# A change to a kernel

A Trainium2 kernel in Tile. Each change is traced through the code before it is run; then its result is given, and at the end why.

## The inputs

From the reference program:

~~~python
D_MODEL = 1024
BATCH = 1
SEQ = 256
DEPTH = 2
CHUNK = 64
N_MEM = 256
ROPE_THETA = 10000.0
LN_EPS = 1e-5
POOL_GROUPS = 4
POOL_GROUP_DIM = 128
POOL_WINDOWS = (2, 4, 8, 16)
POOL_WIDTH = POOL_GROUPS * POOL_GROUP_DIM
ATT_HEADS = 8
ATT_HEAD_DIM = 64
ATT_WIDTH = ATT_HEADS * ATT_HEAD_DIM
IDX_HEADS = 8
IDX_HEAD_DIM = 64
TOPK_MAX = 256
Q_BLOCK = 128
MEM_HEADS = 4
MEM_HEAD_DIM = 128
MEM_WIDTH = MEM_HEADS * MEM_HEAD_DIM
N_BRANCH = 3
BRANCH_WIDTH = 512
IN_WIDTHS = (POOL_WIDTH, ATT_WIDTH, ATT_WIDTH, ATT_WIDTH, IDX_HEADS * IDX_HEAD_DIM,
             IDX_HEAD_DIM, IDX_HEADS, MEM_WIDTH, N_BRANCH * D_MODEL)
D_IN = sum(IN_WIDTHS)
N_EXPERTS = 16
N_GROUPS = 4
EXPERTS_PER_GROUP = N_EXPERTS // N_GROUPS
TOP_K_EXPERTS = 2
GROUP_SCORE_TOPK = 2
D_EXPERT = 512
MOE_BLOCK = 128
DN_ALPHA = (2 * DEPTH) ** 0.25
DN_BETA = (8 * DEPTH) ** -0.25
kernel_name = 'hybrid_pool_dsa_mem_moe_deepnorm'
_drawn_inputs = setup_inputs
def setup_inputs(seed: int = 0) -> dict:
    key = jax.random.key(seed)
    ks = jax.random.split(key, 20)
    f32 = jnp.float32
    nrm = lambda k, shape, scale: jax.random.normal(k, shape, f32) * scale
    return {
        'x': nrm(ks[0], (BATCH, SEQ, D_MODEL), 1.0),
        'mem': nrm(ks[1], (BATCH, N_MEM, D_MODEL), 1.0),
        'positions': jnp.broadcast_to(jnp.arange(SEQ, dtype=jnp.int32)[None], (BATCH, SEQ)),
        'w_in': nrm(ks[2], (DEPTH, D_MODEL, D_IN), D_MODEL ** -0.5),
        'b_in': nrm(ks[3], (DEPTH, D_IN), 0.02),
        'pool_w': nrm(ks[4], (DEPTH, POOL_GROUPS, POOL_GROUP_DIM, POOL_GROUP_DIM), POOL_GROUP_DIM ** -0.5),
        'pool_scale': 1.0 + nrm(ks[5], (DEPTH, POOL_WIDTH), 0.02),
        'w_mem_kv': nrm(ks[6], (DEPTH, D_MODEL, 2 * MEM_WIDTH), D_MODEL ** -0.5),
        'w_br': nrm(ks[7], (DEPTH, N_BRANCH, BRANCH_WIDTH, D_MODEL), DN_BETA * BRANCH_WIDTH ** -0.5),
        'w_out': nrm(ks[8], (DEPTH, D_MODEL, D_MODEL), DN_BETA * D_MODEL ** -0.5),
        'ln1_g': 1.0 + nrm(ks[9], (DEPTH, D_MODEL), 0.02),
        'ln1_b': nrm(ks[10], (DEPTH, D_MODEL), 0.02),
        'w_router': nrm(ks[11], (D_MODEL, N_EXPERTS), D_MODEL ** -0.5),
        'router_bias': nrm(ks[12], (N_EXPERTS,), 0.01),
        'w1': nrm(ks[13], (DEPTH, N_EXPERTS, D_MODEL, D_EXPERT), D_MODEL ** -0.5),
        'w3': nrm(ks[14], (DEPTH, N_EXPERTS, D_MODEL, D_EXPERT), D_MODEL ** -0.5),
        'w2': nrm(ks[15], (DEPTH, N_EXPERTS, D_EXPERT, D_MODEL), DN_BETA * D_EXPERT ** -0.5),
        'ln2_g': 1.0 + nrm(ks[16], (DEPTH, D_MODEL), 0.02),
        'ln2_b': nrm(ks[17], (DEPTH, D_MODEL), 0.02),
    }
def setup_inputs(seed=0):
    import zlib
    import numpy as np
    out = dict(_drawn_inputs(seed))
    spreads = {}
    factors = {'b_in': 3.962, 'pool_scale': 6.046}
    for name, (base, spread) in spreads.items():
        noise = np.random.default_rng([zlib.crc32(name.encode()), seed]).standard_normal(out[name].shape)
        drawn = base * np.exp(spread * noise) if base else spread * noise
        out[name] = __import__('jax').numpy.asarray(drawn.astype(out[name].dtype))
    for name, factor in factors.items():
        out[name] = (out[name] * factor).astype(out[name].dtype)
    return out
~~~

## The kernel

This version passes the check below. Parts that the changes do not touch are left out, as marked.

~~~python
import math
from contextlib import ExitStack
import numpy as np
import concourse.bacc as _bacc
import concourse.bass as bass
import concourse.tile as tile
from concourse import mybir
from concourse.bass_utils import run_bass_kernel_spmd
F32 = mybir.dt.float32
F32R = mybir.dt.float32r
BF = mybir.dt.bfloat16
I32 = mybir.dt.int32
U32 = mybir.dt.uint32
AF = mybir.ActivationFunctionType
OP = mybir.AluOpType
AX = mybir.AxisListType
PSUM = bass.MemoryType.PSUM
D = 1024
T = 256
NL = 2
NE = 16
CAP = 64
ALPHA = float((2 * NL) ** 0.25)
EPS = 1e-5
WINDOWS = (2, 4, 8, 16)
LOOK = 2
BACK = 2.0
POLL = 2
GLIM = 2.6
VLIM = 1.0
TOL = 0.0
HOOK = None
C_ID, C_RK, C_FIX, C_I4, C_SGN, C_INVF, C_TRI, C_N = 0, 128, 192, 256, 260, 261, 262, 390
P_BC, P_PS, P_LN, P_RB, P_WR, P_N = 0, 90, 98, 162, 178, 306
B_IQ, B_Q, B_K, B_MQ, B_U, B_G, B_IKW, NB = 0, 4, 8, 12, 16, 20, 44, 45
class Clock:
    WAIT = 0.15
    def __init__(self):
        self.c = {e: 0.0 for e in "PVAG"}
        self.w, self.r, self.banks = {}, {}, {}
    @staticmethod
    def _key(a):
        ap = a.ap
        lo = a.offset % ap[0][0]
        return a.tensor.name, lo, lo + sum((c - 1) * st for st, c in ap[1:]) + 1
    @staticmethod
    def _size(a):
        n = 1
        for _, c in a.ap[1:]:
            n *= c
        return n
    def when(self, a):
        n, lo, hi = self._key(a)
        return max([t for l, h, t in self.w.get(n, ()) if l < hi and lo < h], default=0.0)
    def now(self, e):
        return max(self.c[e], self.c["P"])
    def alloc(self, tag, bufs, t):
        b = self.banks.setdefault(tag, [None] * bufs)
        old = b[-bufs]
        n = t.tensor.name
        b.append(n)
        self.w[n] = [(0, 1 << 20, self.r.get(old, 0.0))]
        return t
    def bank(self, tag, k):
        b = self.banks.get(tag)
        if b is None:
            return 0.0
        bufs = {"pj": 2, "at": 4, "tr": 2}[tag]
        return max(self.r.get(b[len(b) - bufs + i], 0.0) for i in range(k))
    def cost(self, e, outs, ins, kind):
        if e == "P":
            o = outs[0]
            if kind == "transpose":
                return 0.115
            four = str(ins[0].dtype).endswith("float32") and str(ins[1].dtype).endswith("float32")
            if four and o.start_partition() >= 64 and ins[0].shape[-1] <= 64:
                return 0.02
            return max(64, self._size(o)) * (4 if four else 1) / 2400.0
        n = max(self._size(a) for a in outs + ins)
        if e == "V":
            return 0.07 + 1.04e-3 * n
        if e == "A":
            return 0.12 + 0.83e-3 * n
        return 0.15 + 2.1e-3 * n
    def add(self, e, outs, ins, kind):
        t = self.c[e]
        for a in ins + outs:
            t = max(t, self.when(a) + self.WAIT)
        t += self.cost(e, outs, ins, kind)
        self.c[e] = t
        for a in ins:
            n = a.tensor.name
            self.r[n] = max(self.r.get(n, 0.0), t)
        for a in outs:
            n, lo, hi = self._key(a)
            self.w[n] = [x for x in self.w.get(n, ()) if not (lo <= x[0] and x[1] <= hi)] + [(lo, hi, t)]
class Engine:
    def __init__(self, eng, key, clock):
        self.eng, self.key, self.clock = eng, key, clock
    def __getattr__(self, kind):
        f = getattr(self.eng, kind)
        def call(*args, **kw):
            aps = [a for a in args if hasattr(a, "tensor")]
            outs = [kw[k] for k in ("out", "accum_out") if k in kw]
            if "out" not in kw:
                outs.insert(0, aps.pop(0))
            ins = aps + [v for k, v in kw.items() if k not in ("out", "accum_out") and hasattr(v, "tensor")]
            self.clock.add(self.key, outs, ins, kind)
            return f(*args, **kw)
        return call
def body(tc, out, xT, xtok, memT, pos, cst, par, pw, vb, lnr, wi, wik, wm, wb, wo, w1, w3, w2):
    nc = tc.nc
    ctx = ExitStack()
    clk = Clock()
    V, S, G, PE = (Engine(e, k, clk) for e, k in ((nc.vector, "V"), (nc.scalar, "A"), (nc.gpsimd, "G"), (nc.tensor, "P")))
    ctx.enter_context(tc.manual_schedule())
    cp = ctx.enter_context(tc.tile_pool(name="cp", bufs=1))
    slots = ctx.enter_context(tc.tile_pool(name="slots", bufs=1))
    spl = ctx.enter_context(tc.tile_pool(name="spl", bufs=1))
    sm = ctx.enter_context(tc.tile_pool(name="sm", bufs=2))
    ps = ctx.enter_context(tc.tile_pool(name="ps", bufs=2, space=PSUM))
    def pj(name):
        return clk.alloc("pj", 2, ps.tile([128, 512], F32, name=name, tag="pj", bufs=2))
    def at(name):
        return clk.alloc("at", 4, ps.tile([128, 512], F32, name=name, tag="at", bufs=4))
    def tr(name):
        return clk.alloc("tr", 2, ps.tile([128, 512], F32, name=name, tag="tr", bufs=2))
    NH = 20
    fl_ = [f"H{i}" for i in range(NH)]
    held = {}
    stream = []
    live = {}
    nxt = [0]
    limit = [0]
    def take(name, shape, dt=F32):
        assert fl_, (name, sorted(held))
        h = fl_.pop(0)
        held[name] = h
        return slots.tile(shape, dt, name=name, tag=h)
    def pump():
        while nxt[0] < len(stream) and fl_ and len(live) < limit[0]:
            key, shape, src = stream[nxt[0]]
            t = take("ck_" + "_".join(map(str, key)), shape)
            nc.sync.dma_start(t, src)
            live[key] = t
            nxt[0] += 1
    def free(*names):
        for n in names:
            fl_.append(held.pop(n))
        pump()
    def ring(n):
        limit[0] = n
        pump()
    def get(*key):
        return live[key]
    def done(*key):
        live.pop(key)
        free("ck_" + "_".join(map(str, key)))
    def plan(l):
        def add(key, src, c):
            stream.append(((l,) + key, [128, src.shape[-1] // c, c], src.rearrange("p (k c) -> p k c", c=c)))
        pos_ = {"iq": 0, "q": 1, "k": 2, "v": 3, "mq": 4, "u": 5}
        order = ("iq", "ikw", "mk", "mv", "q", "k", "v", "u", "mq") if l == 0 else (
            "mk", "mv", "iq", "ikw", "q", "k", "v", "u", "mq")
        for nm in order:
            if nm == "mk" and l:
                stream.insert(len(stream) - 12, ((l, "memraw", 0), [128, 8, 256], memT.rearrange("p (k c) -> p k c", c=256)))
            if nm == "ikw":
                add((nm, 0), wik[l], 72)
            else:
                for i in range(2):
                    add((nm, i), wm[l, 2 * (nm == "mv") + i] if nm in ("mk", "mv") else wi[l, 2 * pos_[nm] + i], 256)
        for i in range(12):
            add(("g", i), wi[l, 12 + i], 256)
        for i in range(8):
            add(("wb", i), wb[l, i], 128)
        for i in range(4):
            add(("wo", i), wo[l, i], 256)
        for j in range(NE // 2):
            for nm, w in (("w1", w1), ("w3", w3), ("w2", w2)):
                c = 1024 if nm == "w2" else 512
                for hh in range(2):
                    for e in (2 * j, 2 * j + 1):
                        add((nm, e, hh), w[l, e, :, 2048 * hh:2048 * hh + 2048], c)
    for l in range(NL):
        plan(l)
    C = cp.tile([128, C_N], F32, name="C")
    P = cp.tile([128, P_N], F32, name="P")
    xt = cp.tile([128, 2, D], F32, name="xt")
    ident = C[:, C_ID:C_ID + 128]
    wr = P[:, P_WR:P_WR + 128].rearrange("p (k e) -> p k e", e=16)
    tri = cp.tile([128, 128], BF, name="tri")
    ones = cp.tile([128, 128], BF, name="ones")
    onef = cp.tile([1, 128], F32, name="onef")
    half = cp.tile([128, 2], F32, name="half")
    gs8 = cp.tile([128, 2, 8], F32, name="gs8")
    cosT = cp.tile([128, T], F32, name="cosT")
    sinT = cp.tile([128, T], F32, name="sinT")
    def bc1(a, n):
        return a.rearrange("p (o k) -> p o k", o=1).broadcast_to([128, n, a.shape[-1]])
    def bcl(a, n):
        return a.rearrange("p (k o) -> p k o", o=1).broadcast_to([128, a.shape[-1], n])
    def bias(l, b):
        return P[:, P_BC + l * NB + b:P_BC + l * NB + b + 1]
    def ln_col(l, w, k):
        o = P_LN + (l * 4 + w) * 8 + k
        return P[:, o:o + 1]
    queue = []
    chains = []
    flags = {}
    def run_chains(force=False):
        moved = True
        while moved:
            moved = False
            if not force and max(clk.c["V"], clk.c["A"]) > clk.c["P"] + BACK:
                return
            for ch in list(chains):
                r = ch[1]
                if r is not None and not ((force and r[0]) or r[1]()):
                    continue
                try:
                    ch[1] = next(ch[0])
                except StopIteration:
                    chains.remove(ch)
                moved = True
                break
    def chain(g):
        chains.append([g, None])
    def flag(*names):
        return False, lambda: all(n in flags for n in names)
    def rdy(*aps, bank=None, n=1, e="P"):
        return True, lambda: (all(clk.when(a) + clk.WAIT <= clk.now(e) + (e != "P") * TOL for a in aps)
                              and (bank is None or clk.bank(bank, n) + clk.WAIT <= clk.now(e)))
    deferred = []
    def run_deferred():
        while deferred:
            deferred.pop(0)()
    def unit(view, a, b, fn):
        queue.append((split(view, a, b), fn))
        run_deferred()
        if len(queue) > LOOK:
            step()
    def step():
        (h, lo), fn = queue.pop(0)
        fn(h, lo)
        run_chains()
    def flush():
        while queue:
            run_deferred()
            step()
        run_deferred()
    def settle(upto=None):
        while chains and upto not in flags:
            n = len(chains), clk.c["P"]
            run_chains()
            if (len(chains), clk.c["P"]) == n:
                k = [c[1] for c in chains]
                run_chains(True)
                if k == [c[1] for c in chains]:
                    assert queue
                    flush()
    def split_x(raw, nm):
        hi = take(nm + "_h", [128, 8, 256], F32R)
        lo = take(nm + "_l", [128, 8, 256], F32R)
        for q in range(4):
            qs = slice(2 * q, 2 * q + 2)
            S.copy(hi[:, qs], raw[:, qs])
            V.tensor_tensor(lo[:, qs], raw[:, qs], hi[:, qs].bitcast(F32), op=OP.subtract)
        return hi, lo
    nsplit = [0]
    nmm = [0]
    def split(view, a, b):
        r = nsplit[0] % 3
        if r == 2:
            t = slots.tile([128, 2, 1024], F32R, name="wsp", tag=held["sp3"])
        else:
            t = spl.tile([128, 2, 1024], F32R, name="wsp", tag=f"sp{r}")
        hi = t[:, 0, 0:a * b].rearrange("p (a b) -> p a b", b=b)
        lo = t[:, 1, 0:a * b].rearrange("p (a b) -> p a b", b=b)
        S.copy(hi, view)
        nsplit[0] += 1
        fast = clk.c["G"] + 2.3 < clk.c["P"] + GLIM and clk.c["V"] > clk.c["P"] + VLIM
        (G if fast else V).tensor_tensor(lo, view, hi.bitcast(F32), op=OP.subtract)
        return hi, lo
    def mm3(p, ah, al, bh, bl, first, last):
        PE.matmul(p, ah, bh, start=first, stop=False)
        PE.matmul(p, ah, bl, start=False, stop=False)
        PE.matmul(p, al, bh, start=False, stop=last)
        nmm[0] += 1
        if not last and nmm[0] % POLL == 0:
            run_chains()
    def unit_cm(l, nm, i, c, x, evac, m=128, last=False):
        ck = get(l, nm, i)
        def fn(h, lo):
            p = pj(nm)[0:m, 0:256]
            for k in range(8):
                mm3(p, h[:, k], lo[:, k], x[0][:, k], x[1][:, k], k == 0, k == 7)
            evac(p)
        unit(ck[:, :, c * m:(c + 1) * m], 8, m, fn)
        if last:
            done(l, nm, i)
    def units_cm4(l, nm, x, evac):
        for i in range(2):
            for c in range(2):
                def ev(p, b=2 * i + c):
                    evac(b, p)
                    if b == 3:
                        flags[nm] = 1
                unit_cm(l, nm, i, c, x, ev, last=c == 1)
    def units_tm(l, nm, x, evac):
        for hf in range(2):
            ck = get(l, nm, hf)
            box = []
            for u in range(2):
                def fn(h, lo, u=u, hf=hf, box=box):
                    if u == 0:
                        box.extend((at if hf else pj)(nm) for _ in range(2))
                    for i in range(2):
                        for kk in range(4):
                            k = 4 * u + kk
                            xs = slice(i * 128, (i + 1) * 128)
                            mm3(box[i][:, 0:256], x[0][:, k, xs], x[1][:, k, xs], h[:, kk], lo[:, kk], k == 0, k == 7)
                    if u == 1:
                        for i in range(2):
                            evac(i, hf, box[i][:, 0:256])
                        if hf == 1:
                            flags[nm] = 1
                unit(ck[:, 4 * u:4 * u + 4, :], 4, 256, fn)
            done(l, nm, hf)
    def swaps(s, t):
        for a, b in ((0, 32), (32, 0), (64, 96), (96, 64)):
            if a < 64:
                S.copy(s[a:a + 32], t[b:b + 32])
            else:
                V.tensor_copy(s[a:a + 32], t[b:b + 32])
                yield
    def rotate(t, s, nb):
        G.tensor_tensor(s, s, bc1(sinT, nb), op=OP.mult)
        V.tensor_tensor(t, t, bc1(cosT, nb), op=OP.mult)
        yield rdy(s, e="V")
        V.tensor_tensor(t, t, s, op=OP.add)
    def rstd_of(mv):
        ve = sm.tile([128, 2], F32, name="ve", tag="ve")
        y = sm.tile([128, 2], F32, name="yn", tag="yn")
        z = sm.tile([128, 2], F32, name="zn", tag="zn")
        V.tensor_scalar(ve, mv[:, :, 1], EPS, None, op0=OP.add)
        G.tensor_tensor(y, ve, half[:, 0:2], op=OP.pow)
        V.tensor_tensor(z, y, y, op=OP.mult)
        V.tensor_tensor(z, z, ve, op=OP.mult)
        V.tensor_scalar(z, z, -0.5, 1.5, op0=OP.mult, op1=OP.add)
        V.tensor_tensor(y, y, z, op=OP.mult)
        return y
    def load_gb(l, w):
        gb = take("gb", [128, 2, D])
        o = (l * 4 + w) * D
        nc.gpsimd.dma_start(gb, bass.AP(tensor=lnr.tensor, offset=lnr.offset + o, ap=[[0, 128], [D, 2], [1, D]]))
        return gb
    def affine_pool(gb):
        for i in range(2):
            G.tensor_tensor(xt[:, i], xt[:, i], gb[:, 0], op=OP.mult)
            G.tensor_tensor(xt[:, i], xt[:, i], gb[:, 1], op=OP.add)
        free("gb")
    def row_pairs(nm, lhs, rhs, i):
        K = 128 * (i + 1)
        done_ = {}
        def box(h):
            if h % 4 == 0:
                for d in range(2):
                    done_[h + d] = at(nm).rearrange("p (a k) -> p a k", k=256)
                for hh in range(h, h + 4):
                    r = slice((hh % 2) * 64, (hh % 2) * 64 + 64)
                    PE.matmul(done_[h + hh % 2][:, (hh - h) // 2, 0:K], lhs[r, hh // 2, i * 128:(i + 1) * 128], rhs(r, hh),
                              start=True, stop=True)
            return done_[h]
        return box
    def rope_tables(posi):
        ang = sm.tile([128, T], F32, name="ang", tag="e0")
        V.tensor_copy(ang, posi)
        V.tensor_scalar(ang, ang, rc[:, 1:2], None, op0=OP.mult)
        terms = []
        rest = 2.0 * math.pi
# ... lines 382 to 387 left out
        n = sm.tile([128, T], F32, name="n", tag="e2")
        magic = 1.5 * 2.0 ** 23
        for big in (2.0 ** 14, 1.0):
            V.tensor_scalar(n, ang, 1.0 / (2.0 * math.pi * big), magic, op0=OP.mult, op1=OP.add)
            V.tensor_scalar(n, n, magic, None, op0=OP.subtract)
            yield
            for c in terms:
                V.scalar_tensor_tensor(ang, n, -c * big, ang, op0=OP.mult, op1=OP.add)
            yield
        lim = float(np.nextafter(np.float32(math.pi), np.float32(0)))
        V.tensor_scalar(ang, ang, lim, -lim, op0=OP.min, op1=OP.max)
        S.activation(sinT, ang, AF.Sin)
        V.tensor_scalar(n, ang, math.pi / 2, -2.0 * math.pi, op0=OP.is_gt, op1=OP.mult)
        V.scalar_tensor_tensor(n, ang, math.pi / 2, n, op0=OP.add, op1=OP.add)
        V.tensor_scalar(n, n, lim, -lim, op0=OP.min, op1=OP.max)
        V.tensor_scalar(sinT, sinT, rc[:, 0:1], None, op0=OP.mult)
        S.activation(cosT, n, AF.Sin)
        flags["rope"] = 1
        yield
    posi = sm.tile([128, T], I32, name="posi", tag="e1")
    nc.sync.dma_start(posi, bass.AP(tensor=pos.tensor, offset=pos.offset, ap=[[0, 128], [1, T]]))
    rc = cp.tile([128, 2], F32, name="rc")
    nc.sync.dma_start(rc, cst[:, C_SGN:C_SGN + 2])
    xraw = take("xraw", [128, 8, 256])
    xv = xT.rearrange("p (k t) -> p k t", t=T)
    for hf in range(2):
        nc.sync.dma_start(xraw[:, 4 * hf:4 * hf + 4], xv[:, 4 * hf:4 * hf + 4])
    ring(1)
    nc.sync.dma_start(P, par)
    ring(2)
    nc.sync.dma_start(C, cst)
    ring(3)
    memraw = take("memraw", [128, 8, 256])
    nc.sync.dma_start(memraw, memT.rearrange("p (k t) -> p k t", t=T))
    ring(8)
    G.memset(ones, 1.0)
    G.memset(onef, 1.0)
    G.memset(half, -0.5)
    G.memset(gs8, -3.0e38)
    list(rope_tables(posi))
    X = {"x": split_x(xraw, "x")}
    free("xraw")
    def tables():
        yield True, lambda: clk.c["P"] > 20.0
        V.tensor_copy(tri, C[:, C_TRI:C_TRI + 128])
        nc.gpsimd.dma_start(xt, xtok.rearrange("p (i d) -> p i d", d=D))
    chain(tables())
    def begin_layer(l):
        take("sp3", [128, 2048])
        aux = take("aux", [128, 2048])
        nc.gpsimd.dma_start(aux[:, 1024:1536], bass.AP(tensor=vb.tensor, offset=vb.offset + l * 512, ap=[[0, 128], [1, 512]]))
        nc.gpsimd.dma_start(aux[:, 1536:2048], pw[l])
        return aux
    for l in range(NL):
        E = {"mem": mem_hl, "aux": next_aux} if l else {"aux": begin_layer(0)}
        def mem_units():
            mem = E["mem"]
            mkv = take("mkv", [128, 2, 4, 256])
            E["mkv"] = mkv
            units_cm4(l, "mk", mem, lambda c, p: S.copy(mkv[:, 0, c], p))
            mvv = mkv[:, 1].rearrange("p (i a) t -> p i (a t)", i=2)
            units_tm(l, "mv", mem, lambda i, hf, p: S.copy(mvv[:, i, hf * 256:(hf + 1) * 256], p))
        if l:
            mem_units()
            flush()
            settle("x")
            flags.clear()
            flags["mk"] = flags["mv"] = flags["rope"] = 1
            free("mem_h", "mem_l")
        x = X["x"]
        ring(9)
        aux = E["aux"]
        vbt = aux[:, 1024:1536]
        iqs = take("iqs", [128, 2, 4, 256])
        us = take("us", [128, 2, 4, 256])
        iq, u = iqs[:, 0], us[:, 0]
        ikw = sm.tile([72, 256], F32, name="ikw", tag="e0")
        ikt = aux[:, 0:512].rearrange("p (a t) -> p a t", t=256)
        iw = sm.tile([128, 2, 8], F32, name="iw", tag="iw", bufs=1)
        bmask = [aux[:, 512 + 256 * i:768 + 256 * i] for i in range(2)]
        def c_index():
            yield flag("iq")
            yield rdy(iq)
            yield from swaps(iqs[:, 1], iq)
            yield flag("ikw", "rope")
            yield rdy(ikw)
            for a in (0, 64):
# ... lines 475 to 487 left out
            for i in range(2):
                K = 128 * (i + 1)
                sc = bmask[i]
                box = row_pairs("idx", iq, lambda r, hh: ik[r, 0:K], i)
                for h in (0, 1, 4, 5):
                    if h % 4 == 0:
# ... lines 494 to 496 left out
                    rel = sm.tile([128, 2, 256], F32, name="rel", tag="a2", bufs=4)
                    S.activation(rel[:, :, 0:K], p[:, :, 0:K], AF.Relu)
                    yield rdy(rel, e="V")
                    for a in range(2):
                        hh = h + 2 * a
                        if hh == 0:
                            V.tensor_scalar(sc[:, 0:K], rel[:, a, 0:K], iw[:, i, hh:hh + 1], None, op0=OP.mult)
                        else:
                            V.scalar_tensor_tensor(sc[:, 0:K], rel[:, a, 0:K], iw[:, i, hh:hh + 1], sc[:, 0:K],
                                                   op0=OP.mult, op1=OP.add)
                    yield
                V.memset(sc[0:64, K - 64:K], -3.0e38)
                for r in range(8):
                    m8 = sm.tile([128, 8], F32, name="m8", tag="m8")
                    V.max(m8, sc[:, 0:K])
                    V.match_replace(sc[:, 0:K], m8, sc[:, 0:K], -3.3e38)
                    yield
                V.tensor_scalar(sc[:, 0:K], sc[:, 0:K], float(np.float32(-3.3e38)), -1.0e30,
                                op0=OP.not_equal, op1=OP.mult)
            flags["idx"] = 1
        def c_rot():
            yield flag("q")
            if l == 0:
                free("mem_h", "mem_l")
            yield rdy(q)
            yield from swaps(us[:, 1], q)
            yield rdy(us[:, 1], e="V")
            yield from rotate(q, us[:, 1], 4)
            yield flag("k")
            yield rdy(k_)
            yield from swaps(us[:, 1], k_)
            yield rdy(us[:, 1], e="V")
            yield from rotate(k_, us[:, 1], 4)
            flags["rot"] = 1
        def c_att():
            yield flag("idx", "rot", "v")
            free("iqs")
            dsa, pp, pT = E["dsa"], E["pp"], E["pT"]
            for i in range(2):
                K = 128 * (i + 1)
                nk = i + 1
                mx = sm.tile([128, 8], F32, name="mx", tag="mx")
                nm = sm.tile([128, 8], F32, name="nm", tag="nm")
                su = sm.tile([128, 8], F32, name="su", tag="su")
                box = row_pairs("s", q, lambda r, hh: k_[r, hh // 2, 0:K], i)
                for h in (0, 1, 4, 5):
                    if h % 4 == 0:
# ... lines 544 to 546 left out
                    for a in range(2):
                        hh = h + 2 * a
                        V.tensor_tensor_reduce(out=pp[:, hh, 0:K], in0=p[:, a, 0:K], in1=bmask[i][:, 0:K], scale=1.0,
                                               scalar=-3.0e38, op0=OP.add, op1=OP.max, accum_out=mx[:, hh:hh + 1])
                    yield
                V.tensor_scalar(nm, mx, -0.125, None, op0=OP.mult)
                yield rdy(nm, e="A")
                for h in range(8):
# ... lines 555 to 560 left out
                for h in range(8):
                    V.tensor_scalar(pp[:, h, 0:K], pp[:, h, 0:K], su[:, h:h + 1], None, op0=OP.mult)
                    if h % 4 == 3:
                        yield
                pTv = pT[:, 0:8 * K].rearrange("p (h b t) -> p h b t", b=nk, t=128)
                nh_ = 4 // nk
                for h in range(0, 8, nh_):
# ... lines 568 to 573 left out
                    yield rdy(p, e="A")
                    S.copy(pTv[:, h:h + nh_].rearrange("p h b t -> p (h b t)"), p)
                for hp in range(4):
                    yield rdy(pTv[:, 2 * hp:2 * hp + 2], bank="tr")
# ... lines 578 to 584 left out
                    yield rdy(p, e="A")
                    S.copy(dsa[:, 0, hp, ts_], p[:, 0:128])
                    yield rdy(dsa[:, 0, hp, ts_], e="V")
                    V.tensor_tensor(dsa[:, 1, hp, ts_], p[:, 0:128], dsa[:, 0, hp, ts_].bitcast(F32), op=OP.subtract)
            free("qk", "pp", "pT")
            flags["att"] = 1
        def c_mem():
            yield flag("mq", "mk", "mv")
# ... lines 593 to 600 left out
            for i in range(2):
                ts_ = slice(i * 128, (i + 1) * 128)
                mx = sm.tile([128, 4], F32, name="mmx", tag="mmx")
                nm = sm.tile([128, 4], F32, name="mnm", tag="mnm")
                su = sm.tile([128, 4], F32, name="msu", tag="msu")
# ... lines 606 to 680 left out
        def ev_bias(t, b0):
            return lambda c, p: S.activation(t[:, c], p, AF.Identity, bias=bias(l, b0 + c))
        units_cm4(l, "iq", x, ev_bias(iq, B_IQ))
        def ev(p):
            S.activation(ikw, p, AF.Identity, bias=bias(l, B_IKW)[0:72])
            flags["ikw"] = 1
# ... lines 687 to 706 left out
        def c_sig():
            yield flag("att", "memo")
            for b in range(0, 24, 4):
                yield False, lambda: "raw" + str(b + 3) in flags or "sig" in flags
                n = len([c for c in range(b, b + 4) if "raw" + str(c) in flags])
                if n:
                    t = gt[b // 8][:, b % 8:b % 8 + n]
                    S.activation(t, t, AF.Sigmoid)
                    yield
                if n < 4:
                    break
# ... lines 718 to 723 left out
                def ev(p, b=2 * gi + c):
                    raw = "att" not in flags or "memo" not in flags
                    S.activation(gt[b // 8][:, b % 8], p, AF.Identity if raw else AF.Sigmoid, bias=bias(l, B_G + b))
                    flags["raw" + str(b) if raw else "sig"] = 1
# ... lines 728 to 730 left out
        def begin_wb():
            free("x_h", "x_l", "aux")
            mg.extend(take("mg_" + a, [128, 8, 256], F32R) for a in "hl")
            ring(9)
            return load_gb(l, 0)
        brs = (E["pl"], E["dsa"], E["memo"])
        for c in range(8):
            ck = get(l, "wb", c)
            box = {}
            def wb_mm(h, lo, n, k0):
                p = (pj("wb") if n < 2 else tr("wb"))[:, 0:256]
                for k in range(4):
                    mm3(p, h[:, k0 + k], lo[:, k0 + k], brs[n][:, 0, k], brs[n][:, 1, k], k == 0, k == 3)
                return p
            def fa(h, lo, c=c, box=box):
                if c == 0:
                    E["gb"] = begin_wb()
                m = sm.tile([128, 256], F32, name="m", tag="e0")
                m2 = sm.tile([128, 256], F32, name="m2", tag="e2")
                box["m"], box["m2"] = m, m2
                p = wb_mm(h, lo, 0, 0)
                V.tensor_tensor(m, p, gt[0][:, c], op=OP.mult)
                p = wb_mm(h, lo, 1, 4)
                V.tensor_tensor(m2, p, gt[1][:, c], op=OP.mult)
                (V if c == 7 else G).tensor_tensor(m, m, m2, op=OP.add)
            def fb(h, lo, c=c, box=box):
                m = box["m"]
                m3 = sm.tile([128, 256], F32, name="m3", tag="e1")
                p = wb_mm(h, lo, 2, 0)
                V.tensor_tensor(m3, p, gt[2][:, c], op=OP.mult)
                V.tensor_tensor(m, m, m3, op=OP.add)
                def fin():
                    S.copy(mg[0][:, c], m)
                    V.tensor_tensor(mg[1][:, c], m, mg[0][:, c].bitcast(F32), op=OP.subtract)
                deferred.append(fin)
# ... lines 766 to 768 left out
        st = sm.tile([128, 2, 4, 6], F32, name="st", tag="st")
        po = {}
        for g, kq in ((0, 0), (1, 0), (0, 1), (1, 1), (2, 0), (2, 1), (3, 0), (3, 1)):
            ck = get(l, "wo", g)
            def fo(h, lo, g=g, kq=kq):
                if kq == 0:
                    po[g] = [at("wo") for _ in range(2)]
# ... lines 776 to 793 left out
        mv = sm.tile([128, 2, 2], F32, name="mvar", tag="mvar")
# ... lines 795 to 800 left out
        wrg = sm.tile([128, 8, 16], F32, name="wrg", tag="wrg", bufs=1)
        crow = sm.tile([1, 16], F32, name="crow", tag="crow", bufs=1)
# ... lines 803 to 830 left out
        def rt(shape, name, dt=F32):
            return sm.tile(shape, dt, name=name, tag="r_" + name, bufs=1)
# ... lines 833 to 868 left out
        V.tensor_scalar(mb, val, float(np.float32(2.0e38)), None, op0=OP.is_equal)
# ... lines 870 to 883 left out
        PT, PQ = {}, {}
        def onehot(qd):
            Pq = sm.tile([128, 2, 256], F32R, name="Pq", tag="a2", bufs=4)
            PQ[qd] = Pq
            for i in range(2):
                V.tensor_tensor(Pq[:, i].rearrange("p (e r) -> p e r", r=64), bc1(C[:, C_RK:C_RK + 64], 4),
                                bcl(rkm[:, i, 4 * qd:4 * qd + 4], 64), op=OP.is_equal)
        def gather(qd):
            Pq = PQ[qd]
            for c in range(8):
                o = (tr("gx") if c % 2 == 0 else pj("gx"))[:, 0:256]
                for i in range(2):
                    for hl in range(2):
                        PE.matmul(o, nh[hl][:, i, c * 128:(c + 1) * 128], Pq[:, i],
                                  start=i == 0 and hl == 0, stop=i == 1 and hl == 1)
                if c % 2 == 0:
                    S.activation(xg[:, c], o, AF.Identity, bias=ln_col(l, 1, c), scale=ln_col(l, 0, c))
                else:
                    V.tensor_scalar(xg[:, c], o, ln_col(l, 0, c), ln_col(l, 1, c), op0=OP.mult, op1=OP.add)
        def gates_moe():
            tmp = rt([128, 2, 16], "tmp")
            V.tensor_tensor(tmp, mb, sco, op=OP.mult)
            ws = rt([128, 2], "ws")
            V.tensor_reduce(ws, tmp, axis=AX.X, op=OP.add)
            V.reciprocal(ws, ws)
            V.tensor_tensor(Gt, tmp, bcl(ws, 16), op=OP.mult)
            V.scalar_tensor_tensor(Go, rkv[:, 0:2], float(CAP), Gt, op0=OP.is_ge, op1=OP.mult)
            cm = rt([128, 1], "cm")
            V.tensor_reduce(cm, rkv[:, 2], axis=AX.X, op=OP.max)
            V.tensor_scalar(fl, cm[0:1], float(CAP), None, op0=OP.is_gt)
        def placement(qd):
# ... lines 915 to 929 left out
            t = sm.tile([128, 2, 256], F32R, name="PT", tag="a2", bufs=4)
            V.tensor_copy(t, p.rearrange("p (j t) -> p j t", t=256))
            PT[qd] = t
        def overflow():
            v_ = nc.values_load(fl[0:1, 0:1], min_val=0, max_val=1)
            with tc.If(v_ > 0):
                xo = spl.tile([128, 8, 256], F32, name="xo", tag="sp0")
                for k in range(8):
                    p = tr("oxt")
                    for i in range(2):
                        PE.matmul(p[:, i * 128:(i + 1) * 128], nh[0][:, i, k * 128:(k + 1) * 128].bitcast(F32),
                                  ident, start=True, stop=False)
                        PE.matmul(p[:, i * 128:(i + 1) * 128], nh[1][:, i, k * 128:(k + 1) * 128].bitcast(F32),
                                  ident, start=False, stop=True)
                    V.tensor_scalar(xo[:, k], p[:, 0:256], ln_col(l, 0, k), ln_col(l, 1, k), op0=OP.mult, op1=OP.add)
                for e in range(NE):
                    yo = [at("yo") for _ in range(4)]
                    for f in range(4):
                        wt = spl.tile([128, 2, 8, 128], F32, name="wt", tag="sp1")
                        fs = slice(f * 128, (f + 1) * 128)
                        nc.sync.dma_start(wt[:, 0], w1[l, e].rearrange("p (k c) -> p k c", c=512)[:, :, fs])
                        nc.sync.dma_start(wt[:, 1], w3[l, e].rearrange("p (k c) -> p k c", c=512)[:, :, fs])
                        ph = [pj("oh1"), pj("oh3")]
                        for w in range(2):
                            for k in range(8):
                                PE.matmul(ph[w][:, 0:256], wt[:, w, k], xo[:, k], start=k == 0, stop=k == 7)
                        ht = sm.tile([128, 256], F32, name="ht", tag="e0")
                        S.activation(ht, ph[0][:, 0:256], AF.Silu)
                        V.tensor_tensor(ht, ht, ph[1][:, 0:256], op=OP.mult)
                        w2t = spl.tile([128, 1024], F32, name="w2t", tag="sp1")
                        nc.sync.dma_start(w2t, w2[l, e].rearrange("p (k c) -> p k c", c=1024)[:, f])
                        for i in range(2):
                            for hf in range(2):
                                PE.matmul(yo[2 * i + hf], ht[:, i * 128:(i + 1) * 128], w2t[:, hf * 512:(hf + 1) * 512],
                                          start=f == 0, stop=f == 3)
                    for i in range(2):
                        for hf in range(2):
                            xs = xt[:, i, hf * 512:(hf + 1) * 512]
                            V.scalar_tensor_tensor(xs, yo[2 * i + hf], Go[:, i, e:e + 1], xs, op0=OP.mult, op1=OP.add)
        st2 = sm.tile([128, 2, 2, 6], F32, name="st2", tag="st")
        def combine(j, yt, stats=False):
            for i in range(2):
                for hf in range(2):
# ... lines 973 to 976 left out
                    if j == 0:
                        V.scalar_tensor_tensor(xs, xs, ALPHA, p, op0=OP.mult, op1=OP.add)
                    else:
                        V.tensor_tensor(xs, xs, p, op=OP.add)
                    if stats:
                        V.bn_stats(st2[:, i, hf], xs)
        onehot(0)
        gather(0)
        affine_pool(E["gb"])
        ring(17)
        gates_moe()
        onehot(1)
        prev = None
        for j in range(NE // 2):
            qd, jj = j // 2, j % 2
            if j == NE // 2 - 1 and l + 1 < NL:
                mem_hl = split_x(get(l + 1, "memraw", 0), "mem")
                done(l + 1, "memraw", 0)
                ring(8)
            if j == NE // 2 - 2:
                free("nh_h", "nh_l")
            if j == 1:
                combine(*prev)
                prev = None
                overflow()
            eA, eB = 2 * j, 2 * j + 1
            hp = {}
            hs = spl.tile([128, 4, 512], F32, name="hs", tag="sp0")
            for nm in ("w1", "w3"):
                p = at("h" + nm)
                for hh in range(2):
                    for kk in range(4):
                        k = 4 * hh + kk
                        for a, e in ((0, eA), (1, eB)):
                            o = jj * 128 + a * 64
                            PE.matmul(p[a * 64:(a + 1) * 64], xg[:, k, o:o + 64], get(l, nm, e, hh)[:, kk],
                                      start=k == 0, stop=k == 7)
                    done(l, nm, eA, hh)
                    done(l, nm, eB, hh)
                hp[nm] = p
                if nm == "w1":
                    S.activation(hs[:, 0], p, AF.Silu)
            V.tensor_tensor(hs[:, 1], hs[:, 0], hp["w3"], op=OP.mult)
            if jj == 0:
                placement(qd)
            if prev is not None:
                combine(*prev)
            if jj == 1 and qd < 3:
                gather(qd + 1)
                if qd < 2:
                    onehot(qd + 2)
            if j == NE // 2 - 1:
                free("xg")
            p = tr("ht")
            for f in range(4):
                PE.transpose(p[:, f * 128:(f + 1) * 128], hs[:, 1, f * 128:(f + 1) * 128], ident)
            S.copy(hs[:, 2], p)
            hT = hs[:, 2].rearrange("p (f s) -> p f s", s=128)
            yp = [pj("y"), pj("y")]
            for f in range(4):
                for hf in range(2):
                    for a, e in ((0, eA), (1, eB)):
                        PE.matmul(yp[hf][a * 64:(a + 1) * 64], hT[:, f, a * 64:(a + 1) * 64],
                                  get(l, "w2", e, f // 2)[:, f % 2, hf * 512:(hf + 1) * 512], start=f == 0, stop=f == 3)
                if f % 2 == 1:
                    done(l, "w2", eA, f // 2)
                    done(l, "w2", eB, f // 2)
            if j == NE // 2 - 1:
                yt = take("yt", [128, 2, 2, 512], F32R)
            else:
                yt = spl.tile([128, 2, 2, 512], F32R, name="yt", tag="sp1")
            for hf in range(2):
                S.activation(yt[:, 0, hf], yp[hf], AF.Copy, scale=gsl[:, j:j + 1])
                V.scalar_tensor_tensor(yt[:, 1, hf], yp[hf], gsl[:, j:j + 1], yt[:, 0, hf].bitcast(F32),
                                       op0=OP.mult, op1=OP.subtract)
            prev = (j, yt)
        if l + 1 == NL:
            gb = load_gb(l, 2)
        last_yt = prev[1]
        def tail_stats():
            combine(NE // 2 - 1, last_yt, True)
            mv2 = sm.tile([128, 2, 2], F32, name="mvar2", tag="mvar")
            for i in range(2):
                V.bn_aggr(mv2[:, i], st2[:, i])
            return mv2
        if l + 1 < NL:
            def next_x(l=l):
                mv2 = tail_stats()
                free("yt")
                gb = load_gb(l, 2)
                yield
                y2 = rstd_of(mv2)
                for i in range(2):
                    V.tensor_scalar(xt[:, i], xt[:, i], mv2[:, i, 0:1], y2[:, i:i + 1], op0=OP.subtract, op1=OP.mult)
                xr = take("xraw", [128, 8, 256])
                hi = take("x_h", [128, 8, 256], F32R)
                lo = take("x_l", [128, 8, 256], F32R)
                for k in range(8):
                    yield rdy(xt, bank="tr")
                    p, o = tr("xtr"), 0
                    for i in range(2):
                        PE.transpose(p[:, o + i * 128:o + (i + 1) * 128], xt[:, i, k * 128:(k + 1) * 128], ident)
                    if k % 2 == 0:
                        S.activation(xr[:, k], p[:, o:o + 256], AF.Identity, bias=ln_col(l, 3, k), scale=ln_col(l, 2, k))
                    else:
                        V.tensor_scalar(xr[:, k], p[:, o:o + 256], ln_col(l, 2, k), ln_col(l, 3, k), op0=OP.mult, op1=OP.add)
                        qs = slice(k - 1, k + 1)
                        S.copy(hi[:, qs], xr[:, qs])
                        V.tensor_tensor(lo[:, qs], xr[:, qs], hi[:, qs].bitcast(F32), op=OP.subtract)
                X["x"] = (hi, lo)
                free("xraw")
                flags["x"] = 1
                for i in range(2):
                    for o, op in ((0, OP.mult), (1, OP.add)):
                        yield True, lambda t=clk.c["P"] + 9.0: clk.c["P"] >= t
                        G.tensor_tensor(xt[:, i], xt[:, i], gb[:, o], op=op)
                free("gb")
            next_aux = begin_layer(l + 1)
            chain(next_x())
        else:
            mv2 = tail_stats()
            y2 = rstd_of(mv2)
            for i in range(2):
                for hf in range(2):
                    xs = xt[:, i, hf * 512:(hf + 1) * 512]
                    V.scalar_tensor_tensor(xs, xs, mv2[:, i, 0:1], gb[:, 0, hf * 512:(hf + 1) * 512], op0=OP.subtract, op1=OP.mult)
                    V.scalar_tensor_tensor(xs, xs, y2[:, i:i + 1], gb[:, 1, hf * 512:(hf + 1) * 512], op0=OP.mult, op1=OP.add)
                    nc.sync.dma_start(out[0, i * 128:(i + 1) * 128, hf * 512:(hf + 1) * 512], xs)
    ctx.close()
def constants():
# ... lines 1107 to 1116 left out
    c[:, C_INVF] = inv[p % 32]
    c[:, C_TRI:C_TRI + 128] = p[:, None] < p[None, :]
    return c
def kmajor(w):
    return np.ascontiguousarray(w.reshape(-1, 128, w.shape[-1]).transpose(1, 0, 2)).reshape(128, -1)
def kernel(x, mem, positions, w_in, b_in, pool_w, pool_scale, w_mem_kv, w_br, w_out, ln1_g, ln1_b,
           w_router, router_bias, w1, w3, w2, ln2_g, ln2_b):
    A = lambda a: np.asarray(a)
    x, mem, w_in, b_in = A(x), A(mem), A(w_in), A(b_in)
    w_mem_kv, w_br, w_out, w1, w3, w2 = A(w_mem_kv), A(w_br), A(w_out), A(w1), A(w3), A(w2)
    segs = {"iq": 2048, "q": 512, "k": 1024, "v": 1536, "mq": 2632, "u": 0}
# ... lines 1128 to 1131 left out
    arr["xtok"] = kmajor(x[0])
    arr["memT"] = kmajor(mem[0].T)
    arr["pos"] = A(positions).astype(np.int32).reshape(1, T)
    arr["cst"] = constants()
    par = np.zeros((128, P_N), np.float32)
    for l in range(NL):
        cols = [2048, 512, 1024, 2632, 0] + [3144 + 512 * i for i in range(6)]
        for i, s in enumerate(cols):
# ... lines 1140 to 1142 left out
        for w, g in enumerate((ln1_g, ln1_b, ln2_g, ln2_b)):
            o = P_LN + (l * 4 + w) * 8
            par[:, o:o + 8] = A(g)[l].reshape(8, 128).T
    par[:, P_RB:P_RB + 16] = A(router_bias)[None]
    par[:, P_WR:P_WR + 128] = kmajor(A(w_router))
    arr["par"] = par
    arr["pw"] = np.ascontiguousarray(A(pool_w).transpose(0, 2, 1, 3)).reshape(NL, 128, 512)
    arr["vb"] = np.ascontiguousarray(b_in[:, 1536:2048])
    arr["lnr"] = np.stack([A(ln1_g), A(ln1_b), A(ln2_g), A(ln2_b)], axis=1).copy()
    arr["wi"] = np.stack([np.stack([kmajor(w_in[l][:, s:s + 256]) for s in starts]) for l in range(NL)])
    arr["wik"] = np.stack([kmajor(w_in[l][:, 2560:2632]) for l in range(NL)])
    arr["wm"] = np.stack([np.stack([kmajor(w_mem_kv[l][:, s:s + 256]) for s in range(0, D, 256)]) for l in range(NL)])
    arr["wb"] = np.stack([np.stack([kmajor(w_br[l].reshape(1536, D)[:, s:s + 128]) for s in range(0, D, 128)])
                          for l in range(NL)])
    arr["wo"] = np.stack([np.stack([kmajor(w_out[l][:, s:s + 256]) for s in range(0, D, 256)]) for l in range(NL)])
    for n, w in (("w1", w1), ("w3", w3)):
        arr[n] = np.ascontiguousarray(w.reshape(NL, NE, 8, 128, 512).transpose(0, 1, 3, 2, 4)).reshape(NL, NE, 128, 4096)
    arr["w2"] = np.ascontiguousarray(w2.reshape(NL, NE, 4, 128, 1024).transpose(0, 1, 3, 2, 4)).reshape(NL, NE, 128, 4096)
    nc = _bacc.Bacc("TRN2", target_bir_lowering=False, num_devices=1)
    aps = {n: nc.dram_tensor(n, a.shape, mybir.dt.from_np(a.dtype), kind="ExternalInput").ap() for n, a in arr.items()}
    o = nc.dram_tensor("out_0_dram", (1, T, D), F32, kind="ExternalOutput").ap()
    with tile.TileContext(nc) as tc:
        body(tc, o, **aps)
    r = run_bass_kernel_spmd(nc, [arr], core_ids=[0])
    return r.results[0]["out_0_dram"]
~~~

## The check

Each version is built for the chip and then run in the instruction-level simulator with its race detector on. The run must end, and the outputs must be finite and agree with the reference within bounds. A version can fail by a data race, a semaphore race, a deadlock, NaN or inf, wrong values, a read of memory that it has not written, or a refusal by the build. The simulator fills memory that was never written with NaN and refuses most reads of bytes that still belong to an earlier tile. Tile gives a tile its slot at its first write; tiles of one tag take their slots in the order in which the code first writes them, while other ready work may be reordered; a deadlock over slots is found when the kernel is built.

## Change 1, to the kernel above

~~~diff
--- before.py
+++ after.py
@@ -35,9 +35,10 @@
 B_IQ, B_Q, B_K, B_MQ, B_U, B_G, B_IKW, NB = 0, 4, 8, 12, 16, 20, 44, 45
 class Clock:
     WAIT = 0.15
+    SAME = {"P": 0.0, "V": 0.12, "A": 0.12, "G": 0.12}
     def __init__(self):
         self.c = {e: 0.0 for e in "PVAG"}
-        self.w, self.r, self.banks = {}, {}, {}
+        self.w, self.r, self.banks, self.psum = {}, {}, {}, set()
     @staticmethod
     def _key(a):
         ap = a.ap
@@ -49,9 +50,9 @@
         for _, c in a.ap[1:]:
             n *= c
         return n
-    def when(self, a):
+    def when(self, a, e):
         n, lo, hi = self._key(a)
-        return max([t for l, h, t in self.w.get(n, ()) if l < hi and lo < h], default=0.0)
+        return max([t + (self.WAIT if by != e else self.SAME[e]) for l, h, t, by in self.w.get(n, ()) if l < hi and lo < h], default=0.0)
     def now(self, e):
         return max(self.c[e], self.c["P"])
     def alloc(self, tag, bufs, t):
@@ -59,7 +60,8 @@
         old = b[-bufs]
         n = t.tensor.name
         b.append(n)
-        self.w[n] = [(0, 1 << 20, self.r.get(old, 0.0))]
+        self.psum.add(n)
+        self.w[n] = [(0, 1 << 20, self.r.get(old, 0.0), "")]
         return t
     def bank(self, tag, k):
         b = self.banks.get(tag)
@@ -77,15 +79,17 @@
                 return 0.02
             return max(64, self._size(o)) * (4 if four else 1) / 2400.0
         n = max(self._size(a) for a in outs + ins)
+        psum = any(a.tensor.name in self.psum for a in outs + ins)
         if e == "V":
-            return 0.07 + 1.04e-3 * n
+            half = not psum and kind in ("tensor_copy", "tensor_scalar")
+            return 0.07 + (0.6e-3 if half else 1.04e-3) * n
         if e == "A":
-            return 0.12 + 0.83e-3 * n
+            return (0.05 if kind == "copy" else 0.14) + 0.83e-3 * n + 0.09 * (len(outs) - 1)
         return 0.15 + 2.1e-3 * n
     def add(self, e, outs, ins, kind):
         t = self.c[e]
         for a in ins + outs:
-            t = max(t, self.when(a) + self.WAIT)
+            t = max(t, self.when(a, e))
         t += self.cost(e, outs, ins, kind)
         self.c[e] = t
         for a in ins:
@@ -93,7 +97,7 @@
             self.r[n] = max(self.r.get(n, 0.0), t)
         for a in outs:
             n, lo, hi = self._key(a)
-            self.w[n] = [x for x in self.w.get(n, ()) if not (lo <= x[0] and x[1] <= hi)] + [(lo, hi, t)]
+            self.w[n] = [x for x in self.w.get(n, ()) if not (lo <= x[0] and x[1] <= hi)] + [(lo, hi, t, e)]
 class Engine:
     def __init__(self, eng, key, clock):
         self.eng, self.key, self.clock = eng, key, clock
@@ -106,7 +110,10 @@
                 outs.insert(0, aps.pop(0))
             ins = aps + [v for k, v in kw.items() if k not in ("out", "accum_out") and hasattr(v, "tensor")]
             self.clock.add(self.key, outs, ins, kind)
-            return f(*args, **kw)
+            r = f(*args, **kw)
+            if HOOK is not None:
+                HOOK(r, self.key, self.clock.c[self.key], outs[0].tensor.name)
+            return r
         return call
 def body(tc, out, xT, xtok, memT, pos, cst, par, pw, vb, lnr, wi, wik, wm, wb, wo, w1, w3, w2):
     nc = tc.nc
@@ -165,6 +172,9 @@
         for nm in order:
             if nm == "mk" and l:
                 stream.insert(len(stream) - 12, ((l, "memraw", 0), [128, 8, 256], memT.rearrange("p (k c) -> p k c", c=256)))
+                for i in range(2):
+                    stream.insert(len(stream) - 4, ((l, "mk", i), [128, 8, 256], wm[l, i].rearrange("p (k c) -> p k c", c=256)))
+                continue
             if nm == "ikw":
                 add((nm, 0), wik[l], 72)
             else:
@@ -229,7 +239,7 @@
     def flag(*names):
         return False, lambda: all(n in flags for n in names)
     def rdy(*aps, bank=None, n=1, e="P"):
-        return True, lambda: (all(clk.when(a) + clk.WAIT <= clk.now(e) + (e != "P") * TOL for a in aps)
+        return True, lambda: (all(clk.when(a, e) <= clk.now(e) + (e != "P") * TOL for a in aps)
                               and (bank is None or clk.bank(bank, n) + clk.WAIT <= clk.now(e)))
     deferred = []
     def run_deferred():
@@ -437,23 +447,23 @@
         aux = take("aux", [128, 2048])
         nc.gpsimd.dma_start(aux[:, 1024:1536], bass.AP(tensor=vb.tensor, offset=vb.offset + l * 512, ap=[[0, 128], [1, 512]]))
         nc.gpsimd.dma_start(aux[:, 1536:2048], pw[l])
-        return aux
+        return {"aux": aux, "mkv": take("mkv", [128, 2, 4, 256])}
+    def mk_units(l, mem, mkv):
+        units_cm4(l, "mk", mem, lambda c, p: S.copy(mkv[:, 0, c], p))
     for l in range(NL):
-        E = {"mem": mem_hl, "aux": next_aux} if l else {"aux": begin_layer(0)}
+        E = ahead if l else begin_layer(0)
         def mem_units():
             mem = E["mem"]
-            mkv = take("mkv", [128, 2, 4, 256])
-            E["mkv"] = mkv
-            units_cm4(l, "mk", mem, lambda c, p: S.copy(mkv[:, 0, c], p))
+            mkv = E["mkv"]
+            if l == 0:
+                mk_units(l, mem, mkv)
             mvv = mkv[:, 1].rearrange("p (i a) t -> p i (a t)", i=2)
             units_tm(l, "mv", mem, lambda i, hf, p: S.copy(mvv[:, i, hf * 256:(hf + 1) * 256], p))
         if l:
+            flags.clear()
+            flags["mk"] = flags["rope"] = 1
             mem_units()
-            flush()
             settle("x")
-            flags.clear()
-            flags["mk"] = flags["mv"] = flags["rope"] = 1
-            free("mem_h", "mem_l")
         x = X["x"]
         ring(9)
         aux = E["aux"]
@@ -516,8 +526,7 @@
             flags["idx"] = 1
         def c_rot():
             yield flag("q")
-            if l == 0:
-                free("mem_h", "mem_l")
+            free("mem_h", "mem_l")
             yield rdy(q)
             yield from swaps(us[:, 1], q)
             yield rdy(us[:, 1], e="V")
@@ -1027,6 +1036,11 @@
                     onehot(qd + 2)
             if j == NE // 2 - 1:
                 free("xg")
+                if l + 1 < NL:
+                    ahead = begin_layer(l + 1)
+                    ahead["mem"] = mem_hl
+                    mk_units(l + 1, mem_hl, ahead["mkv"])
+                    flush()
             p = tr("ht")
             for f in range(4):
                 PE.transpose(p[:, f * 128:(f + 1) * 128], hs[:, 1, f * 128:(f + 1) * 128], ident)
@@ -1091,7 +1105,6 @@
                         yield True, lambda t=clk.c["P"] + 9.0: clk.c["P"] >= t
                         G.tensor_tensor(xt[:, i], xt[:, i], gb[:, o], op=op)
                 free("gb")
-            next_aux = begin_layer(l + 1)
             chain(next_x())
         else:
             mv2 = tail_stats()
~~~

### Trace

1. The diff in order.
- Clock: adds `SAME`, a `psum` name set, a fourth field `by` in each write record, `when(a, e)`, and new costs.
- Engine: calls `HOOK` if it is not None.
- `plan`: for l=1, inserts `("mk",0)` and `("mk",1)` four entries from the end and skips the ordinary `mk` chunks.
- `rdy`: calls `when(a, e)`.
- `begin_layer`: also takes slot `mkv` and returns a dict. `mk_units` is new.
- Layer start: `E = ahead`; clear and preset of flags come before `mem_units()`; the `flush()` and the free of `mem_h`/`mem_l` go.
- `c_rot`: frees `mem_h`, `mem_l` in both layers.
- Expert loop, j=7 of layer 0: after `free("xg")`, runs `begin_layer(1)`, four `mk` units and `flush()`, between the w3 product and the transposes of `hs`. Touches tags sp0, sp1, sp3, pj.
- The old `next_aux` call goes.

2. Clock records. `alloc` writes `(0, 1 << 20, ..., "")`, `add` writes `(lo, hi, t, e)`, and `when` unpacks four fields. The filter in `add` reads only x[0] and x[1]. The other printed calls to `when` are in `rdy` and `add`, both converted. `bank` does not read `self.w`. `HOOK = None`, so it is not called. These numbers steer when generators are advanced and which engine does a subtraction; they are not semaphores. That closes on the field counts.

3. Stream order. When l=1 is planned, the stream ends with pair j=7: w1 ×4, w3 ×4, w2 ×4. `memraw` goes in at len-12, before w1. `mk0` goes in at len-4, before w2; `mk1` at the new len-4 lands after mk0, still before w2. The order is memraw, w1×4, w3×4, mk0, mk1, w2×4, mv0. Does `get(1,"mk",0)` find its key? At j=7 `ring(8)` is set, and the eight w1/w3 chunks are then retired by `done`, each followed by `pump`. Up to eight later entries can be live, mk0, mk1 and the w2s foremost. The shape [128,8,256] equals 2048/256 blocks. The DMA writes the tile before the split reads it, under the key that is asked for.

4. Slots H0..H19 at that point. Held: mem_h, mem_l, up to 8 live chunks, then sp3, aux, mkv: 13. Later yt, gb, xraw, x_h, x_l make 18. `take` asserts only on an empty list, so the printed names fit in 20 there. Early in layer 1: mem 2, sp3, aux, mkv, x 2, gb, 9 chunks, iqs, us come to 19. That is tight, and further takes lie in the lines left out between `ikw` and `c_sig`, so nothing is claimed about them. Where layer 0 frees its `sp3` is also not printed.

5. Flags. `flags.clear()` now precedes `settle("x")`. Can it erase "x"? `chain(next_x())` is the last statement of iteration 0 and nothing runs chains before the clear, so "x" is set only afterwards. "mv" is set by its last unit, also after the clear. "mk" is preset, and its units were flushed at j=7. `settle` may now run with queued units. No flag is lost.

6. Operands of the moved units. `mk_units(l + 1, mem_hl, ahead["mkv"])` reads `mem_hl`, written by `split_x` at the start of j=7. The evacuation is a ScalarE copy from PSUM into an SBUF slot, the same kind as before. Tag pj has two banks: four allocations by the units and then two by `yp`. Each unit's bank is drained by `S.copy` inside `evac`, so a bank is free for the next one provided the units themselves can run.

7. Split buffers of these units. `unit` calls `split` at once, and `split` picks by `r = nsplit[0] % 3`: r=0 gives tag sp0, r=1 gives sp1, r=2 gives the slot held as sp3. `units_cm4` makes i=0,1 times c=0,1, four units. If nsplit starts at 3n, the tags are sp0, sp1, sp3, sp0; at 3n+1, sp1, sp3, sp0, sp1; at 3n+2, sp3, sp0, sp1, sp3. Every starting count takes sp0 at least once. The pool is `tile_pool(name="spl", bufs=1)`, one slot per tag.

8. Who owns sp0 then? `hs = spl.tile([128, 4, 512], F32, name="hs", tag="sp0")` was first written in this same trip by `S.activation(hs[:, 0], p, AF.Silu)`, then by the `hs[:, 1]` product. After the inserted block come `PE.transpose(... hs[:, 1, ...])`, `S.copy(hs[:, 2], p)` and 16 matmuls that read `hT = hs[:, 2]`. So `hs` is still needed while a `wsp` on sp0 wants the slot. In the old code no split stood between the birth and last read of `hs`: the mk units ran in the next layer.

9. Is sp1 in the same state? The yt of j=6 is on sp1, but `combine(*prev)` reads it before the inserted block, and at j=7 the new yt is in a taken slot. sp1 closes. The sp3 slot is taken afresh by `begin_layer(1)`.

10. Follow sp0. The first write of that `wsp` is `S.copy(hi, view)` on ScalarE. It needs the slot of `hs`, hence the transposes, the copy into `hs[:, 2]` and the y matmuls. In code order `S.copy(hs[:, 2], p)` is behind it on ScalarE, and the transposes are behind the unit's matmuls on TensorE. ScalarE is strict FIFO by the Trainium skill's PSUM page, and matmuls run in program order. That is a cycle.

11. Could reordering rescue it? Suppose the transposes (tag tr) and the copy to `hs[:, 2]` are hoisted. The last readers of `hs`, the y matmuls, write `yp = [pj("y"), pj("y")]`. Tiles of tag pj are first written in code order, so yp comes after the pj tile of the sp0 unit. That tile's first matmul reads the `wsp` on sp0, which waits for `hs`, which waits for the yp matmuls. The cycle stands in any order, and `manual_schedule()` leaves less freedom still.

12. Weighing. Clock, stream, flags and keys close. A possible slot shortage in layer 1 rests on lines left out. The certain fault is the single sp0 slot: `wsp` waits for `hs` and the last readers of `hs` wait for `wsp`. It does not depend on nsplit or timing. Since the new tile waits for the old one's release, old data should not be overwritten; the build should find the slot deadlock. Forecast: deadlock.

Verdict before the run: it deadlocks (chance of passing: 4 in 100).

### Result

The version deadlocked.

~~~text
DeadlockException: Deadlock detected!
Tile wsp_6384 (needed by I-6385, InstTensorCopy from kernel.py::113) is waiting for a slot of tag 'sp0' of pool 'spl' (bufs=1); all of that tag's slots are held by hs_6326.
Tile ck_1_k_1_6545 (needed by I-6546, InstDMACopy from kernel.py::151) is waiting for a slot of tag 'H19' of pool 'slots' (bufs=1); all of that tag's slots are held by ck_1_mk_0_6228.
If the tiles on a line above must be live at the same time, raise bufs= for their tag or give some of them another tag.
  line 1177, in kernel: with tile.TileContext(nc) as tc:
~~~

## Trying a fix

Steps 7 to 11 found it: `wsp_6384`, needed by the copy I-6385, waits for `sp0`, held by `hs_6326`. `ck_1_k_1_6545` waiting for H19, held by `ck_1_mk_0_6228`, likely follows. The last `hs` needs a slot that no split uses.

~~~diff
--- before.py
+++ after.py
@@ -1011,5 +1011,4 @@
             eA, eB = 2 * j, 2 * j + 1
             hp = {}
-            hs = spl.tile([128, 4, 512], F32, name="hs", tag="sp0")
             for nm in ("w1", "w3"):
                 p = at("h" + nm)
@@ -1025,4 +1024,8 @@
                 hp[nm] = p
                 if nm == "w1":
+                    if j == NE // 2 - 1:
+                        hs = take("hs", [128, 4, 512])
+                    else:
+                        hs = spl.tile([128, 4, 512], F32, name="hs", tag="sp0")
                     S.activation(hs[:, 0], p, AF.Silu)
             V.tensor_tensor(hs[:, 1], hs[:, 0], hp["w3"], op=OP.mult)
@@ -1057,4 +1060,5 @@
                     done(l, "w2", eB, f // 2)
             if j == NE // 2 - 1:
+                free("hs")
                 yt = take("yt", [128, 2, 2, 512], F32R)
             else:
~~~

The last `hs` leaves `sp0`, so the four early splits wait only for finished tiles, and the units keep their place. Its 8 KiB per partition equal a chunk. It is taken after four `done` calls on w1 chunks, which leave free slots under `ring(8)`, and freed after its last matmuls. The first run reached the exit of the context, so no `take` failed. Slot names now rotate differently, and a second fault behind the deadlock remains possible; a pass is likelier. Chance of passing: 82 in 100.

The patched version passed the check.

The passing run confirms that giving `hs` its own slot ends the deadlock, with the early units left in place; the patched version was not run on a chip. It cures the fault and gives up one H slot in the last trip, in layer 1 too, where no early units need it. "wait only for finished tiles" is false: the fourth split also waits for the first unit's matmuls. "under `ring(8)`" holds in layer 0 only.

## Why change 1 failed

The deciding rule comes from the code and the message: a one-slot tag cannot give a new tile its slot until the old tile's readers have run. In the kernel before the change, no split stood between the first write and last read of `hs`, because the `mk` units of layer 1 ran after the expert loop.

On a chip. The build stops while the instructions are being ordered, so no program exists and nothing reaches a chip.

The trace in hindsight. Steps 7, 8, 10 and 11 decided it.

Step 3 is false in "Up to eight later entries can be live". `done(l + 1, "memraw", 0)` pumps while the limit is still 17. With 17 live, `ring(8)` removes none, and retiring the eight w1/w3 chunks leaves nine: mk0, mk1, four w2, mv0, mv1, iq0. Step 4's "13" then becomes 14, still within 20; the slot for `hs` makes it 15 in the patched version. Retiring mk0 and mk1 brings the live chunks back to eight before the later takes. Step 4's "18" counts one too many for another reason: `next_x` runs `free("yt")` before it takes `gb`, so `yt` is never held beside `gb`, `xraw`, `x_h` and `x_l`, and the named holdings come to 17. The count of nine assumes free slots allowed 17, which rests on holdings not all printed.

Step 11's remark that `manual_schedule()` leaves less freedom was a guess and was not needed. Step 4's layer 1 doubt rests on left-out lines; the patched version gets through.

To carry over. When a block that draws buffers from rotating one-slot tags is moved, list every tile of those tags first written before the block and still read after it. Step the rotation through each possible starting count to see whether it can or must land on such a tag. A landing is a deadlock where those later reads cannot run before the block's own work; otherwise it is only a wait.
